# A change to a kernel

A Trainium2 kernel in Tile for eight cores. Each change is traced through the code before it is run; then its result is given, and at the end why.

## The inputs

From the reference program:

~~~python
D_MODEL = 1024
BATCH = 1
SEQ = 1024
DEPTH = 1
DEC_BATCH = 1
DEC_SEQ = 4096
PAST_LEN = 128
HEAD_DIM = 64
N_HEADS = 8
KV_HEADS = 2
GROUP = N_HEADS // KV_HEADS
D_ATTN = N_HEADS * HEAD_DIM
D_KV = KV_HEADS * HEAD_DIM
D_CONV = D_MODEL // 2
CONV_GROUPS = 8
D_MIX = D_ATTN + D_CONV
WINDOW = 128
BLOCK = 128
KEY_SPAN = BLOCK + 2 * WINDOW
CONV_K = 31
CONV_PAD = (CONV_K - 1) // 2
PROJ_WIDTH = D_ATTN + 2 * D_KV + D_ATTN + 2 * D_CONV + D_CONV
SPLITS = (D_ATTN, D_ATTN + D_KV, D_ATTN + 2 * D_KV, 2 * D_ATTN + 2 * D_KV,
          2 * D_ATTN + 2 * D_KV + 2 * D_CONV)
EPS = 1e-6
NEG = -1e30
kernel_name = "hymba_swa_conformer_encoder"
_drawn_inputs = setup_float32
def setup_float32(seed: int = 0) -> dict:
    key = jax.random.key(0)
    ks = jax.random.split(key, 12)
    f32 = jnp.float32
    x_prompt = jax.random.normal(ks[0], (BATCH, SEQ, D_MODEL), f32)
    x_sample = jax.random.normal(ks[1], (DEC_BATCH, DEC_SEQ, D_MODEL), f32)
    norm_g = 1.0 + 0.02 * jax.random.normal(ks[2], (DEPTH, D_MODEL), f32)
    w_in = jax.random.normal(ks[3], (DEPTH, D_MODEL, PROJ_WIDTH), f32) * D_MODEL ** -0.5
    attn_sink = 0.5 * jax.random.normal(ks[4], (DEPTH, N_HEADS), f32)
    dw_w = jax.random.normal(ks[5], (DEPTH, CONV_K, D_CONV), f32) * CONV_K ** -0.5
    dw_b = 0.02 * jax.random.normal(ks[6], (DEPTH, D_CONV), f32)
    conv_ln_g = 1.0 + 0.02 * jax.random.normal(ks[7], (DEPTH, D_CONV), f32)
    conv_ln_b = 0.02 * jax.random.normal(ks[8], (DEPTH, D_CONV), f32)
    w_out = jax.random.normal(ks[9], (DEPTH, D_MIX, D_MODEL), f32) * D_MIX ** -0.5
    final_g = 1.0 + 0.02 * jax.random.normal(ks[10], (D_MODEL,), f32)
    return {"x_prompt": x_prompt, "x_sample": x_sample, "norm_g": norm_g, "w_in": w_in,
            "attn_sink": attn_sink, "dw_w": dw_w, "dw_b": dw_b, "conv_ln_g": conv_ln_g,
            "conv_ln_b": conv_ln_b, "w_out": w_out, "final_g": final_g}
def setup_float32(seed=0):
    import zlib
    import numpy as np
    out = dict(_drawn_inputs(seed))
    spreads = {}
    factors = {'norm_g': 6.787,
     'attn_sink': 8.0,
     'dw_b': 18.662,
     'conv_ln_g': 34.932,
     'conv_ln_b': 35.617,
     'final_g': 8.497}
    for name, (base, spread) in spreads.items():
        noise = np.random.default_rng([zlib.crc32(name.encode()), seed]).standard_normal(out[name].shape)
        drawn = base * np.exp(spread * noise) if base else spread * noise
        out[name] = __import__('jax').numpy.asarray(drawn.astype(out[name].dtype))
    for name, factor in factors.items():
        out[name] = (out[name] * factor).astype(out[name].dtype)
    return out
def setup_inputs():
    return {k: jnp.asarray(v).astype(jnp.bfloat16) for k, v in setup_float32(0).items()}
~~~

## The kernel

This version passes the check below.

~~~python
import numpy as np
from concourse import bass, mybir
from concourse.libnrt import PhysicalAddress
from concourse.replica_groups import get_dma_mask_from_physical, logical_to_physical_core_id
BF = mybir.dt.bfloat16
F32 = mybir.dt.float32
ACT = mybir.ActivationFunctionType
ALU = mybir.AluOpType
D = 1024
NB = 5
T = NB * 128
EPS = 1e-6
SEG = (0, 544)
PADT = 704
GROUPS = [list(range(8))]
def input_shard_spec():
    ax = ("core_a", "core_b", "hbm")
    return {"x_prompt": (None, ax, None), "x_sample": (None, ax, None)}
def _tables():
    q = np.arange(128)[:, None]
    j = np.arange(384)[None, :]
    dist = np.abs(q - j + 128)
    far = np.where(dist <= 128, dist, 1e33).astype(np.float32)
    stack = (np.arange(128)[:, None] % 32 == np.arange(32)[None, :]).astype(np.float32)
    ident = np.eye(128, dtype=np.float32)
    edge = np.zeros((8, 2), np.float32)
    edge[0, 0] = 1e33
    edge[7, 1] = 1e33
    return ident, far, stack, edge
def kernel(tc, ins, outs):
    nc = tc.nc
    V, G, A, PE, SP = nc.vector, nc.gpsimd, nc.scalar, nc.tensor, nc.sync
    ident_np, far_np, stack_np, edge_np = _tables()
    ident_d = nc.inline_tensor(ident_np, "k_ident")
    far_d = nc.inline_tensor(far_np, "k_far")
    stack_d = nc.inline_tensor(stack_np, "k_stack")
    edge_d = nc.inline_tensor(edge_np, "k_edge")
    w_in = ins["w_in"][0]
    w_out_d = ins["w_out"][0]
    pid = nc.partition_id()
    from contextlib import ExitStack
    with ExitStack() as top:
        a = top.enter_context(tc.sbuf_pool(name="a", bufs=1))
        ov = top.enter_context(tc.sbuf_pool(name="ov", bufs=1))
        wk = top.enter_context(tc.sbuf_pool(name="wk", bufs=2))
        psum = top.enter_context(tc.psum_pool(name="ps", bufs=2))
        top.enter_context(tc.manual_schedule(engines={nc.gpsimd.engine}))
        x = a.tile([128, NB, D], BF, name="x")
        mixT = a.tile([128, 8, T], BF, name="mixT")
        w_out = a.tile([128, 8, D], BF, name="w_out")
        fg = a.tile([128, D], BF, name="fg")
        ident = a.tile([128, 128], BF, name="ident")
        mhalf = a.tile([128, 8], F32, name="mhalf")
        gate = a.tile([128, 8, T], BF, name="gate")
        qT = a.tile([128, 4, T], BF, name="qT")
        kv = a.tile([128, 2, 9, 128], BF, name="kv")
        h2 = a.tile([128, 4, PADT], BF, name="h2")
        def over(shape, dt, name, offset):
            return ov.tile(shape, dt, name=name, offset=offset)
        hT = over([128, 8, T], BF, "hT", 75264)
        identf = over([128, 128], F32, "identf", 74752)
        kvr = over([128, 10, 768], BF, "kvr", 54272)
        her = over([128, 10, 256], BF, "her", 16384)
        dw = over([32, 512], BF, "dw", 72704)
        V.memset(dw[:], 0.0)
        A.dma_start(out=identf[:], in_=ident_d[:, :])
        ng = a.tile([128, 8], BF, name="ng")
        G.dma_start(out=ng[:], in_=ins["norm_g"][0].rearrange("(k p) -> p k", p=128))
        for tb in range(4):
            SP.dma_start(out=x[:, tb, :], in_=ins["x_sample"][0, tb * 128:(tb + 1) * 128, :])
        SP.dma_start(out=x[:, 4, :], in_=ins["x_prompt"][0])
        w = {}
        offs = {"kv": (512, 256, 16384), "u": (1280, 1024, 0), "ga": (768, 512, 37888), "q": (0, 512, 21504),
                "gc": (2304, 512, 46080)}
        for name, (c0, n, off) in offs.items():
            w[name] = over([128, 8, n], BF, "w_" + name, off)
        pieces = [("q", 0, 512, 4), ("u", 512, 512, 2), ("u", 0, 512, 2), ("ga", 0, 512, 4),
                  ("gc", 0, 512, 8)]
        SP.dma_start(out=w["kv"][:], in_=w_in[:, 512:768].rearrange("(k p) n -> p k n", p=128))
        SP.dma_start(out=dw[0:31, :], in_=ins["dw_w"][0])
        prm = a.tile([128, 3, 4], BF, name="prm")
        for i, nm in enumerate(("dw_b", "conv_ln_g", "conv_ln_b")):
            SP.dma_start(out=prm[:, i, :], in_=ins[nm][0].rearrange("(b p) -> p b", p=128))
        sinkb = a.tile([128, 8], BF, name="sinkb")
        SP.dma_start(out=sinkb[:], in_=ins["attn_sink"][0:1, :].broadcast_to([128, 8]))
        stackf = a.tile([128, 32], F32, name="stackf")
        SP.dma_start(out=stackf[:], in_=stack_d[:, :])
        far = over([128, 384], F32, "far", 69632)
        SP.dma_start(out=far[:], in_=far_d[:, :])
        for name, h, m, kk in pieces:
            c0 = offs[name][0]
            for k in range(0, 8, kk):
                SP.dma_start(out=w[name][:, k:k + kk, h:h + m],
                             in_=w_in[k * 128:(k + kk) * 128, c0 + h:c0 + h + m].rearrange("(k p) n -> p k n", p=128))
        SP.dma_start(out=w_out[:], in_=w_out_d.rearrange("(k p) n -> p k n", p=128))
        V.memset(mhalf[:], -0.5)
        for s in (0, 9):
            V.memset(kvr[:, s, :], 0.0)
        V.memset(h2[:, :, 542:544], 0.0)
        V.memset(h2[:, :, 702:704], 0.0)
        he = a.tile([128, 4, 4, 16], BF, name="he")
        V.memset(he[:], 0.0)
        onesm = a.tile([128, 128], BF, name="onesm")
        V.memset(onesm[:], 1.0 / 512)
        ones1 = a.tile([128, 128], BF, name="ones1")
        V.memset(ones1[:], 1.0)
        V.tensor_copy(ident[:], identf[:])
        ngf = a.tile([128, 8], F32, name="ngf")
        V.tensor_copy(ngf[:], ng[:])
        ss = a.tile([128, NB], F32, name="ss")
        rr = a.tile([128, NB], F32, name="rr")
        kp = psum.tile([128, 512], F32, name="kp", tag="s", bufs=3)
        vp = psum.tile([128, 512], F32, name="vp", tag="s", bufs=3)
        kvp = psum.tile([128, 2, 128], F32, name="kvp", tag="s", bufs=3)
        xn, tp = {}, {}
        def square(tb):
            junk = wk.tile([128, D], BF, name="junk", tag="t1")
            A.activation(junk[:], x[:, tb, :], ACT.Square, scale=1.0 / 32, accum_out=ss[:, tb:tb + 1])
            G.tensor_scalar(ss[:, tb:tb + 1], ss[:, tb:tb + 1], EPS, 0.0, ALU.add, ALU.add)
            G.tensor_tensor(rr[:, tb:tb + 1], ss[:, tb:tb + 1], mhalf[:, 0:1], ALU.pow)
        def normed(tb):
            xn[tb] = wk.tile([128, D], BF, name="xn", tag="t2")
            V.tensor_scalar(xn[tb][:], x[:, tb, :], rr[:, tb:tb + 1], None, ALU.mult)
            tp[tb] = psum.tile([128, 8, 128], BF, name="tp", tag="t")
            for k in range(8):
                PE.transpose(tp[tb][:, k, :], xn[tb][:, k * 128:(k + 1) * 128], ident[:])
        def moved(tb):
            tok = slice(tb * 128, (tb + 1) * 128)
            V.tensor_tensor(hT[:, :, tok], tp[tb][:], ngf[:].unsqueeze(2).broadcast_to([128, 8, 128]), ALU.mult)
        def keys(tb):
            tok = slice(tb * 128, (tb + 1) * 128)
            ko = kp[:, tok] if tb < 4 else kvp[:, 0, :]
            vo = vp[:, tok] if tb < 4 else kvp[:, 1, :]
            for k in range(8):
                PE.matmul(ko, w["kv"][:, k, 0:128], hT[:, k, tok], start=k == 0, stop=k == 7)
            for k in range(8):
                PE.matmul(vo, hT[:, k, tok], w["kv"][:, k, 128:256], start=k == 0, stop=k == 7)
        with tc.manual_schedule(engines={nc.vector.engine, nc.tensor.engine}):
            for tb in range(NB):
                square(tb)
            normed(0)
            normed(1)
            for tb in range(NB):
                moved(tb)
                if tb + 2 < NB:
                    normed(tb + 2)
                keys(tb)
        A.copy(kv[:, 0, 1:5, :].rearrange("p b t -> p (b t)"), kp[:])
        A.copy(kv[:, 1, 1:5, :].rearrange("p b t -> p (b t)"), vp[:])
        A.copy(kv[:, :, 7, :], kvp[:])
        kve = a.tile([128, 2, 3, 128], BF, name="kve")
        edge = a.tile([128, 2], F32, name="edge")
        G.dma_start(out=edge[:], in_=edge_d[bass.ds(pid, 1), :].broadcast_to([128, 2]))
        G.dma_start(out=fg[:], in_=ins["final_g"][None, :].broadcast_to([128, D]))
        for e, s in enumerate((7, 4, 1)):
            V.tensor_copy(kve[:, :, e, :], kv[:, :, s, :])
        with tc.collective(replica_groups=GROUPS, shared_outs=[kvr[:]], sems=1) as cc:
            inc = cc.remote_dma_broadcast_einops(kvr[:, 1:9, :], kve[:].rearrange("p a b c -> p (a b c)"),
                                                 remote_sem=cc.sems[0], repeat="R p f -> S p R f")
            cc.wait_inc(cc.sems[0], inc, acquire=[kvr[:]])
        wq2 = over([128, 8, 4, 2, 64], BF, "wq2", 29696)
        for g in range(2):
            V.tensor_copy(wq2[:, :, :, g, :], w["q"][:, :, g * 256:(g + 1) * 256].rearrange("p k (i n) -> p k i n", i=4))
        prmf = a.tile([128, 3, 4], F32, name="prmf")
        hprm = a.tile([128, 3, 4], F32, name="hprm")
        sink = a.tile([128, 8], F32, name="sink")
        nsink = a.tile([128, 8], F32, name="nsink")
        stack = a.tile([128, 32], BF, name="stack")
        wst = a.tile([128, 16, 8], BF, name="wst")
        wc = a.tile([128, 128, 32], BF, name="wc")
        bias = [over([128, 8, 384], BF, "bias0", 85504), over([128, 8, 384], BF, "bias1", 91648),
                a.tile([128, 8, 384], BF, name="bias2"), a.tile([128, 8, 384], BF, name="bias3")]
        def build_bias(v):
            fv = far
            if v:
                fv = over([128, 384], F32, "farv%d" % v, 71168)
                G.tensor_copy(fv[:], far[:])
                if v & 1:
                    G.tensor_scalar(fv[:, 0:128], far[:, 0:128], edge[:, 0:1], 0.0, ALU.add, ALU.add)
                if v & 2:
                    G.tensor_scalar(fv[:, 256:384], far[:, 256:384], edge[:, 1:2], 0.0, ALU.add, ALU.add)
            for h in range(8):
                G.tensor_scalar(bias[v][:, h, :], fv[:], -(2.0 ** -(h + 1)), 0.0, ALU.mult, ALU.add)
        def params():
            V.tensor_copy(prmf[:], prm[:])
            V.tensor_scalar(hprm[:], prm[:], 0.5, None, ALU.mult)
            V.tensor_copy(sink[:], sinkb[:])
            V.tensor_scalar(nsink[:], sinkb[:], -1.0, None, ALU.mult)
            V.tensor_copy(stack[:], stackf[:])
            dwT = over([32, 16, 32], BF, "dwT", 73728)
            V.transpose(dwT[:].rearrange("p a b -> p (a b)"), dw[:])
            for j in range(4):
                V.tensor_scalar(wst[32 * j:32 * j + 32, :, :], dwT[:, :, j::4], 0.5, None, ALU.mult)
            G.tensor_tensor(wc[:], stack[:].unsqueeze(1).broadcast_to([128, 128, 32]),
                            wst[:].rearrange("p a k -> p (a k)").unsqueeze(2).broadcast_to([128, 128, 32]), ALU.mult)
            build_bias(0)
            build_bias(1)
        def banks(tags):
            while True:
                yield from tags
        def proj(wt, c0, big, small, wait=None):
            for k in range(8):
                lhsT = wt[:, k, c0:c0 + 128]
                PE.matmul(big, lhsT, hT[:, k, 0:512], start=k == 0, stop=k == 7)
                PE.matmul(small, lhsT, hT[:, k, 512:640], start=k == 0, stop=k == 7)
                yield
        BUFS = {"m": 2, "p": 1, "s": 3, "t": 2}
        def bank(tag):
            return psum.tile([128, 512], F32, name="bk_" + tag, tag=tag, bufs=BUFS[tag])
        def gates(nm, tags):
            pp = bank("p")
            o = 0 if nm == "ga" else 4
            for i in range(4):
                pb = bank(next(tags))
                yield from proj(w[nm], i * 128, pb[:], pp[:, i * 128:(i + 1) * 128])
                tg = wk.tile([128, 512], BF, name="tg")
                A.activation(tg[:], pb[:], ACT.Tanh, scale=0.5)
                V.scalar_tensor_tensor(gate[:, o + i, 0:512], tg[:], 1.0, pb[:], ALU.add, ALU.mult)
            tg = wk.tile([128, 512], BF, name="tg")
            A.activation(tg[:], pp[:], ACT.Tanh, scale=0.5)
            V.scalar_tensor_tensor(gate[:, o:o + 4, 512:640], tg[:].rearrange("p (i t) -> p i t", i=4), 1.0,
                                   pp[:].rearrange("p (i t) -> p i t", i=4), ALU.add, ALU.mult)
        def drain(gen):
            for _ in gen:
                pass
        tags = banks(("m", "t", "s"))
        params()
        qp = bank("p")
        for i in range(4):
            qb = bank(next(tags))
            drain(proj(wq2[:].rearrange("p k i g n -> p k (i g n)"), i * 128, qb[:], qp[:, i * 128:(i + 1) * 128]))
            A.mul(qT[:, i, 0:512], qb[:], 0.125)
        A.mul(qT[:, :, 512:640], qp[:].rearrange("p (i t) -> p i t", i=4), 0.125)
        bias_of = (bias[1], bias[0], bias[0], bias[2], bias[3])
        def attention(tb, fill, gated=True):
            bt = bias_of[tb]
            s0 = tb if tb < 4 else 6
            tok = slice(tb * 128, (tb + 1) * 128)
            nm_ = wk.tile([128, 8], F32, name="nm_")
            sm = wk.tile([128, 8], F32, name="sm")
            av = wk.tile([128, 8, 64], F32, name="av", bufs=1)
            def scores(i):
                ps = []
                for g in range(2):
                    sp_ = psum.tile([128, 384], F32, name="sp_", tag="s", bufs=3)
                    PE.matmul(sp_[:], qT[64 * g:64 * g + 64, i, tok],
                              kv[64 * g:64 * g + 64, 0, s0:s0 + 3, :].rearrange("p a t -> p (a t)"),
                              start=True, stop=True)
                    ps.append(sp_)
                out = []
                for g in range(2):
                    h = 4 * g + i
                    V.tensor_tensor_reduce(ps[g][:], ps[g][:], bt[:, h, :], -1.0, nsink[:, h:h + 1],
                                           ALU.add, ALU.min, nm_[:, h:h + 1])
                    p = wk.tile([128, 384], BF, name="p", bufs=4)
                    A.activation(p[:], ps[g][:], ACT.Exp, bias=nm_[:, h:h + 1], scale=-1.0, accum_out=sm[:, h:h + 1])
                    out.append(p)
                return out
            nxt = scores(0)
            yield fill
            for i in range(4):
                cur = nxt
                if i < 3:
                    nxt = scores(i + 1)
                yield fill
                ptv = psum.tile([128, 512], F32, name="ptv", tag="t", bufs=2)
                pt = ptv[:].bitcast(BF)
                for g in range(2):
                    for kb in range(3):
                        c = (g * 3 + kb) * 128
                        PE.transpose(pt[:, c:c + 128], cur[g][:, kb * 128:(kb + 1) * 128], ident[:])
                pts = wk.tile([128, 2, 3, 128], BF, name="pts")
                (V.tensor_copy if i % 2 else A.copy)(pts[:].rearrange("p g k t -> p (g k t)"), pt[:, 0:768])
                yield fill
                for g in range(2):
                    for kb in range(3):
                        PE.matmul(ptv[:, 384 + 64 * g:448 + 64 * g], pts[:, g, kb, :],
                                  kv[:, 1, s0 + kb, 64 * g:64 * g + 64], start=kb == 0, stop=kb == 2)
                A.copy(av[:, i::4, :], ptv[:, 384:512].rearrange("p (g d) -> p g d", g=2))
            es = wk.tile([128, 8], F32, name="es")
            V.tensor_tensor(es[:], nm_[:], sink[:], ALU.add)
            A.activation(es[:], es[:], ACT.Exp)
            den = wk.tile([128, 8], F32, name="den")
            V.tensor_tensor(den[:], es[:], sm[:], ALU.add)
            V.tensor_scalar(den[:], den[:], 0.5, None, ALU.mult)
            rd = wk.tile([128, 8], F32, name="rd")
            V.reciprocal(rd[:], den[:])
            ao = wk.tile([128, 8, 64], BF, name="ao")
            (V if tb in (0, 4) else G).tensor_tensor(ao[:], av[:], rd[:].unsqueeze(2).broadcast_to([128, 8, 64]), ALU.mult)
            yield 2 * fill
            aoT = psum.tile([128, 4, 128], BF, name="aoT", tag="t", bufs=2)
            for i in range(4):
                PE.transpose(aoT[:, i, :], ao[:].rearrange("p h d -> p (h d)")[:, i * 128:(i + 1) * 128], ident[:])
            if gated:
                V.tensor_tensor(mixT[:, 0:4, tok], aoT[:], gate[:, 0:4, tok], ALU.mult)
            else:
                V.tensor_copy(mixT[:, 0:4, tok], aoT[:])
        hc = over([128, 4, T], BF, "hc", 69632)
        def conv():
            pp = bank("p")
            for b in range(4):
                pb = bank("m")
                for k in range(8):
                    for q in range(4):
                        PE.matmul(pb[32 * q:32 * q + 32, :], wc[:, (4 * b + q) * 8 + k, :],
                                  st[:, b, q, 4 * k:4 * k + 512], start=k == 0, stop=k == 7, tile_position=(0, 32 * q))
                    for q in range(4):
                        PE.matmul(pp[32 * q:32 * q + 32, b * 128:(b + 1) * 128], wc[:, (4 * b + q) * 8 + k, :],
                                  st[:, b, q, 544 + 4 * k:544 + 4 * k + 128], start=k == 0, stop=k == 7,
                                  tile_position=(0, 32 * q))
                    if k % 2:
                        yield
                A.activation(hc[:, b, 0:512], pb[:], ACT.Identity, bias=prmf[:, 0, b:b + 1])
                A.activation(hc[:, b, 512:640], pp[:, b * 128:(b + 1) * 128], ACT.Identity, bias=prmf[:, 0, b:b + 1])
        rbs = a.tile([128, T], BF, name="rbs")
        def conv_norm():
            mb, mp = bank("m"), bank("t")
            for b in range(4):
                PE.matmul(mb[:], onesm[:], hc[:, b, 0:512], start=b == 0, stop=b == 3)
                PE.matmul(mp[:, 0:128], onesm[:], hc[:, b, 512:640], start=b == 0, stop=b == 3)
            yield
            V.tensor_tensor(hc[:, :, 512:640], hc[:, :, 512:640], mp[:, 0:128].unsqueeze(1).broadcast_to([128, 4, 128]),
                            ALU.subtract)
            sq = over([128, 4, T], BF, "sq", 33792)
            for b in range(4):
                V.tensor_tensor(hc[:, b, 0:512], hc[:, b, 0:512], mb[:], ALU.subtract)
                (A.activation(sq[:, b, :], hc[:, b, :], ACT.Square) if b % 2 == 0 else
                 G.tensor_tensor(sq[:, b, :], hc[:, b, :], hc[:, b, :], ALU.mult))
                for _ in range(4):
                    yield
            var = bank("t")
            for tb in range(NB):
                for b in range(4):
                    PE.matmul(var[:, tb:tb + 1], sq[:, b, tb * 128:(tb + 1) * 128], onesm[:, 0:1],
                              start=b == 0, stop=b == 3)
            ve = a.tile([128, NB], F32, name="ve")
            V.tensor_scalar(ve[:], var[:, 0:NB], EPS, None, ALU.add)
            rs = a.tile([128, NB], F32, name="rs")
            G.tensor_tensor(rs[:], ve[:], mhalf[:, 0:NB], ALU.pow)
            for _ in range(6):
                yield
            rb, rp = bank("m"), bank("t")
            for tb in range(NB):
                dg = wk.tile([128, 128], BF, name="dg")
                V.tensor_scalar(dg[:], ident[:], rs[:, tb:tb + 1], None, ALU.mult)
                PE.matmul(rb[:, tb * 128:(tb + 1) * 128] if tb < 4 else rp[:, 0:128], ones1[:], dg[:], start=True, stop=True)
            A.copy(rbs[:, 0:512], rb[:])
            A.copy(rbs[:, 512:640], rp[:, 0:128])
        def conv_out():
            for b in range(4):
                z0 = wk.tile([128, T], BF, name="z0", tag="t1")
                V.tensor_tensor(z0[:], hc[:, b, :], rbs[:], ALU.mult)
                tz = wk.tile([128, T], BF, name="tz", tag="t2")
                A.activation(tz[:], z0[:], ACT.Tanh, scale=hprm[:, 1, b:b + 1], bias=hprm[:, 2, b:b + 1])
                V.tensor_scalar(z0[:], z0[:], prmf[:, 1, b:b + 1], prmf[:, 2, b:b + 1], ALU.mult, ALU.add)
                V.tensor_tensor(z0[:], z0[:], gate[:, 4 + b, :], ALU.mult)
                V.scalar_tensor_tensor(mixT[:, 4 + b, :], tz[:], 1.0, z0[:], ALU.add, ALU.mult)
        ev = {1: (0, "e1"), 2: (16384, "e2"), 0: (32768, "e0"), 3: (49152, "e3"), 4: (65536, "e4")}
        cnt = [0]
        P2P = (1, 2, 0, 3, 4)
        last = ExitStack()
        slots = {}
        def open_last():
            for tb in P2P:
                slots[tb] = over([128, 8, D], BF, ev[tb][1], ev[tb][0])
            slots["cc"] = last.enter_context(tc.collective(replica_groups=GROUPS,
                                                           shared_outs=[slots[tb][:] for tb in P2P], sems=len(P2P)))
        def send(tb, o):
            if tb not in P2P:
                every = over([128, 8, D], BF, ev[tb][1], ev[tb][0])
                with tc.collective(replica_groups=GROUPS, shared_outs=[every[:]], sems=1) as cc:
                    inc = cc.remote_dma_broadcast_einops(every[:], o[:], remote_sem=cc.sems[0],
                                                         repeat="R p f -> S p R f")
                    cc.wait_inc(cc.sems[0], inc, acquire=[every[:]])
                return every
            every, cc = slots[tb], slots["cc"]
            sem = cc.sems[P2P.index(tb)]
            for arm in tc.SwitchCoreId([mybir.EngineType.Pool], n=128):
                rank = arm.logical % 8
                root = arm.logical - rank
                dst = [logical_to_physical_core_id(root + r, arm.node_id_4) for r in range(8)]
                to = PhysicalAddress.from_phys(dst[0], node_id=arm.node_id_4)
                masks = [get_dma_mask_from_physical(d, dst[0]) for d in dst]
                cc.remote_dma(every[:, rank, :], o[:], remote_sem=sem, pid=to.pnc, routing_id=to.rid,
                              dma_engine_mask=masks[rank])
                if rank == 0:
                    cc.wait_inc(sem, sum(m.bit_count() for m in masks), acquire=[every[:]])
            return every
        def output(tb):
            n_ = cnt[0] % 2
            cnt[0] += 1
            y = over([128, D], F32, "y%d" % tb, 85504 + 4096 * n_)
            o = over([128, D], BF, "o%d" % tb, 93696 + 2048 * n_)
            s2 = wk.tile([128, 4], F32, name="s2")
            for n in range(2):
                ps = bank("m")
                for k in range(8):
                    PE.matmul(ps[:], mixT[:, k, tb * 128:(tb + 1) * 128], w_out[:, k, n * 512:(n + 1) * 512],
                              start=k == 0, stop=k == 7)
                    yield
                half = slice(n * 512, (n + 1) * 512)
                V.scalar_tensor_tensor(y[:, half], ps[:], 0.25, x[:, tb, half], ALU.mult, ALU.add)
                junk = wk.tile([128, 512], BF, name="junk2")
                A.activation(junk[:], y[:, half], ACT.Square, scale=1.0 / 32, accum_out=s2[:, n:n + 1])
            V.tensor_scalar(s2[:, 2:3], s2[:, 0:1], s2[:, 1:2], EPS, ALU.add, ALU.add)
            G.tensor_tensor(s2[:, 3:4], s2[:, 2:3], mhalf[:, 0:1], ALU.pow)
            V.scalar_tensor_tensor(o[:], y[:], s2[:, 3:4], fg[:], ALU.mult, ALU.mult)
            every = send(tb, o)
            if tb < 4:
                dst = outs[1][0].rearrange("(r b p) f -> b p r f", r=8, b=4)[tb]
            else:
                dst = outs[0][0].rearrange("(r p) f -> p r f", r=8)
            SP.dma_start(out=dst, in_=every[:], cond=pid == 0)
        def mix(main, filler):
            for n in main:
                for _ in range(n):
                    next(filler, None)
        def both(g1, g2):
            live = [g1, g2]
            while live:
                for g in list(live):
                    if next(g, live) is live:
                        live.remove(g)
                    else:
                        yield 1
        def seq(*gens):
            for g in gens:
                for _ in g:
                    yield 1
        for s in (0, 9):
            V.memset(her[:, s, :], 0.0)
        def conv_in():
            for b in range(4):
                if b % 2 == 0:
                    pp = bank("p")
                    pv = pp[:].rearrange("p (b e t) -> p b e t", b=2, e=2)
                gb, vb = bank("m"), bank("m")
                yield from proj(w["u"], 512 + b * 128, gb[:], pv[:, b % 2, 0, :])
                tg = wk.tile([128, 512], BF, name="tg")
                A.activation(tg[:], gb[:], ACT.Tanh, scale=0.5)
                yield from proj(w["u"], b * 128, vb[:], pv[:, b % 2, 1, :])
                V.scalar_tensor_tensor(h2[:, b, 15:527], tg[:], 1.0, vb[:], ALU.add, ALU.mult)
                if b % 2:
                    tg = wk.tile([128, 512], BF, name="tg")
                    tp_ = tg[:, 0:256].rearrange("p (b t) -> p b t", b=2)
                    A.activation(tp_, pv[:, :, 0, :], ACT.Tanh, scale=0.5)
                    V.scalar_tensor_tensor(h2[:, b - 1:b + 1, 559:687], tp_, 1.0, pv[:, :, 1, :], ALU.add, ALU.mult)
            for e, o in enumerate((559, 15, 687 - 15, 527 - 15)):
                V.tensor_copy(he[:, :, e, 0:15], h2[:, :, o:o + 15])
        coll = ExitStack()
        cc = coll.enter_context(tc.collective(replica_groups=GROUPS, shared_outs=[her[:]], sems=1))
        f = conv_in()
        mix(attention(1, 3, False), f)
        mix(attention(2, 3, False), f)
        drain(f)
        inc = cc.remote_dma_broadcast_einops(her[:, 1:9, :], he[:].rearrange("p a b c -> p (a b c)"),
                                             remote_sem=cc.sems[0], repeat="R p f -> S p R f")
        cc.wait_inc(cc.sems[0], inc, acquire=[her[:]])
        coll.close()
        kvr6 = kvr[:].rearrange("p s (a e t) -> p s a e t", a=2, e=3)
        G.tensor_copy(kv[:, :, 0, :], kvr6[:, bass.ds(pid, 1), :, 1, :].squeeze(1))
        G.tensor_copy(kv[:, :, 6, :], kvr6[:, bass.ds(pid, 1), :, 0, :].squeeze(1))
        G.tensor_copy(kv[:, :, 5, :], kvr6[:, bass.ds(pid + 2, 1), :, 2, :].squeeze(1))
        G.tensor_copy(kv[:, :, 8, :], kvr6[:, bass.ds(pid + 2, 1), :, 0, :].squeeze(1))
        build_bias(2)
        build_bias(3)
        her6 = her[:].rearrange("p s (b e t) -> p s b e t", b=4, e=4)
        G.tensor_copy(h2[:, :, 544:559], her6[:, bass.ds(pid, 1), :, 2, 0:15].squeeze(1))
        G.tensor_copy(h2[:, :, 0:15], her6[:, bass.ds(pid, 1), :, 3, 0:15].squeeze(1))
        G.tensor_copy(h2[:, :, 687:702], her6[:, bass.ds(pid + 2, 1), :, 0, 0:15].squeeze(1))
        G.tensor_copy(h2[:, :, 527:542], her6[:, bass.ds(pid + 2, 1), :, 1, 0:15].squeeze(1))
        st = over([128, 4, 4, PADT], BF, "st", 0)
        for q in range(4):
            for j in range(4):
                (SP if j % 2 else G).dma_start(out=st[32 * j:32 * j + 32, :, q, 0:PADT - 3],
                              in_=h2[32 * q:32 * q + 32, :, j:j + PADT - 3])
        f = gates("ga", banks(("m",)))
        mix(attention(0, 3, False), f)
        drain(f)
        for tb in (1, 2, 0):
            tok = slice(tb * 128, (tb + 1) * 128)
            G.tensor_tensor(mixT[:, 0:4, tok], mixT[:, 0:4, tok], gate[:, 0:4, tok], ALU.mult)
        drain(conv())
        f = both(conv_norm(), gates("gc", banks(("m",))))
        mix(attention(3, 4), f)
        drain(f)
        conv_out()
        open_last()
        drain(output(1))
        f = output(2)
        mix(attention(4, 1), f)
        drain(f)
        for tb in (0, 3, 4):
            drain(output(tb))
        last.close()
~~~

## The check

Each version is built for the chip and then run in the instruction-level simulator with its race detector on. The run must end, and the outputs must be finite and agree with the reference within bounds. A version can fail by a data race, a semaphore race, a deadlock, NaN or inf, wrong values, a read of memory that it has not written, or a refusal by the build. The simulator fills memory that was never written with NaN and refuses most reads of bytes that still belong to an earlier tile. Tile gives a tile its slot at its first write; tiles of one tag take their slots in the order in which the code first writes them, while other ready work may be reordered; a deadlock over slots is found when the kernel is built.

## Change 1, to the kernel above

~~~diff
--- before.py
+++ after.py
@@ -135,7 +135,9 @@
                 PE.matmul(ko, w["kv"][:, k, 0:128], hT[:, k, tok], start=k == 0, stop=k == 7)
             for k in range(8):
                 PE.matmul(vo, hT[:, k, tok], w["kv"][:, k, 128:256], start=k == 0, stop=k == 7)
-        with tc.manual_schedule(engines={nc.vector.engine, nc.tensor.engine}):
+        dve_order = ExitStack()
+        dve_order.enter_context(tc.manual_schedule(engines={nc.vector.engine}))
+        with tc.manual_schedule(engines={nc.tensor.engine}):
             for tb in range(NB):
                 square(tb)
             normed(0)
@@ -149,18 +151,18 @@
         A.copy(kv[:, 1, 1:5, :].rearrange("p b t -> p (b t)"), vp[:])
         A.copy(kv[:, :, 7, :], kvp[:])
         kve = a.tile([128, 2, 3, 128], BF, name="kve")
+        for e, s in enumerate((7, 4, 1)):
+            V.tensor_copy(kve[:, :, e, :], kv[:, :, s, :])
+        wq2 = over([128, 8, 4, 2, 64], BF, "wq2", 29696)
+        for g in range(2):
+            V.tensor_copy(wq2[:, :, :, g, :], w["q"][:, :, g * 256:(g + 1) * 256].rearrange("p k (i n) -> p k i n", i=4))
         edge = a.tile([128, 2], F32, name="edge")
         G.dma_start(out=edge[:], in_=edge_d[bass.ds(pid, 1), :].broadcast_to([128, 2]))
         G.dma_start(out=fg[:], in_=ins["final_g"][None, :].broadcast_to([128, D]))
-        for e, s in enumerate((7, 4, 1)):
-            V.tensor_copy(kve[:, :, e, :], kv[:, :, s, :])
         with tc.collective(replica_groups=GROUPS, shared_outs=[kvr[:]], sems=1) as cc:
             inc = cc.remote_dma_broadcast_einops(kvr[:, 1:9, :], kve[:].rearrange("p a b c -> p (a b c)"),
                                                  remote_sem=cc.sems[0], repeat="R p f -> S p R f")
             cc.wait_inc(cc.sems[0], inc, acquire=[kvr[:]])
-        wq2 = over([128, 8, 4, 2, 64], BF, "wq2", 29696)
-        for g in range(2):
-            V.tensor_copy(wq2[:, :, :, g, :], w["q"][:, :, g * 256:(g + 1) * 256].rearrange("p k (i n) -> p k i n", i=4))
         prmf = a.tile([128, 3, 4], F32, name="prmf")
         hprm = a.tile([128, 3, 4], F32, name="hprm")
         sink = a.tile([128, 8], F32, name="sink")
@@ -191,10 +193,9 @@
             V.transpose(dwT[:].rearrange("p a b -> p (a b)"), dw[:])
             for j in range(4):
                 V.tensor_scalar(wst[32 * j:32 * j + 32, :, :], dwT[:, :, j::4], 0.5, None, ALU.mult)
+        def build_wc():
             G.tensor_tensor(wc[:], stack[:].unsqueeze(1).broadcast_to([128, 128, 32]),
                             wst[:].rearrange("p a k -> p (a k)").unsqueeze(2).broadcast_to([128, 128, 32]), ALU.mult)
-            build_bias(0)
-            build_bias(1)
         def banks(tags):
             while True:
                 yield from tags
@@ -225,6 +226,9 @@
                 pass
         tags = banks(("m", "t", "s"))
         params()
+        dve_order.close()
+        for v in range(3):
+            build_bias(v)
         qp = bank("p")
         for i in range(4):
             qb = bank(next(tags))
@@ -308,8 +312,7 @@
                         PE.matmul(pp[32 * q:32 * q + 32, b * 128:(b + 1) * 128], wc[:, (4 * b + q) * 8 + k, :],
                                   st[:, b, q, 544 + 4 * k:544 + 4 * k + 128], start=k == 0, stop=k == 7,
                                   tile_position=(0, 32 * q))
-                    if k % 2:
-                        yield
+                    yield
                 A.activation(hc[:, b, 0:512], pb[:], ACT.Identity, bias=prmf[:, 0, b:b + 1])
                 A.activation(hc[:, b, 512:640], pp[:, b * 128:(b + 1) * 128], ACT.Identity, bias=prmf[:, 0, b:b + 1])
         rbs = a.tile([128, T], BF, name="rbs")
@@ -346,15 +349,16 @@
                 PE.matmul(rb[:, tb * 128:(tb + 1) * 128] if tb < 4 else rp[:, 0:128], ones1[:], dg[:], start=True, stop=True)
             A.copy(rbs[:, 0:512], rb[:])
             A.copy(rbs[:, 512:640], rp[:, 0:128])
-        def conv_out():
+        def conv_out(t0, t1):
+            n = t1 - t0
             for b in range(4):
                 z0 = wk.tile([128, T], BF, name="z0", tag="t1")
-                V.tensor_tensor(z0[:], hc[:, b, :], rbs[:], ALU.mult)
+                V.tensor_tensor(z0[:, 0:n], hc[:, b, t0:t1], rbs[:, t0:t1], ALU.mult)
                 tz = wk.tile([128, T], BF, name="tz", tag="t2")
-                A.activation(tz[:], z0[:], ACT.Tanh, scale=hprm[:, 1, b:b + 1], bias=hprm[:, 2, b:b + 1])
-                V.tensor_scalar(z0[:], z0[:], prmf[:, 1, b:b + 1], prmf[:, 2, b:b + 1], ALU.mult, ALU.add)
-                V.tensor_tensor(z0[:], z0[:], gate[:, 4 + b, :], ALU.mult)
-                V.scalar_tensor_tensor(mixT[:, 4 + b, :], tz[:], 1.0, z0[:], ALU.add, ALU.mult)
+                A.activation(tz[:, 0:n], z0[:, 0:n], ACT.Tanh, scale=hprm[:, 1, b:b + 1], bias=hprm[:, 2, b:b + 1])
+                V.tensor_scalar(z0[:, 0:n], z0[:, 0:n], prmf[:, 1, b:b + 1], prmf[:, 2, b:b + 1], ALU.mult, ALU.add)
+                (G if b % 2 else V).tensor_tensor(z0[:, 0:n], z0[:, 0:n], gate[:, 4 + b, t0:t1], ALU.mult)
+                V.scalar_tensor_tensor(mixT[:, 4 + b, t0:t1], tz[:, 0:n], 1.0, z0[:, 0:n], ALU.add, ALU.mult)
         ev = {1: (0, "e1"), 2: (16384, "e2"), 0: (32768, "e0"), 3: (49152, "e3"), 4: (65536, "e4")}
         cnt = [0]
         P2P = (1, 2, 0, 3, 4)
@@ -364,28 +368,28 @@
             for tb in P2P:
                 slots[tb] = over([128, 8, D], BF, ev[tb][1], ev[tb][0])
             slots["cc"] = last.enter_context(tc.collective(replica_groups=GROUPS,
-                                                           shared_outs=[slots[tb][:] for tb in P2P], sems=len(P2P)))
+                                                           shared_outs=[slots[tb][:] for tb in P2P], sems=len(P2P) + 1))
         def send(tb, o):
-            if tb not in P2P:
-                every = over([128, 8, D], BF, ev[tb][1], ev[tb][0])
-                with tc.collective(replica_groups=GROUPS, shared_outs=[every[:]], sems=1) as cc:
-                    inc = cc.remote_dma_broadcast_einops(every[:], o[:], remote_sem=cc.sems[0],
-                                                         repeat="R p f -> S p R f")
-                    cc.wait_inc(cc.sems[0], inc, acquire=[every[:]])
-                return every
             every, cc = slots[tb], slots["cc"]
-            sem = cc.sems[P2P.index(tb)]
             for arm in tc.SwitchCoreId([mybir.EngineType.Pool], n=128):
                 rank = arm.logical % 8
                 root = arm.logical - rank
                 dst = [logical_to_physical_core_id(root + r, arm.node_id_4) for r in range(8)]
                 to = PhysicalAddress.from_phys(dst[0], node_id=arm.node_id_4)
                 masks = [get_dma_mask_from_physical(d, dst[0]) for d in dst]
-                cc.remote_dma(every[:, rank, :], o[:], remote_sem=sem, pid=to.pnc, routing_id=to.rid,
-                              dma_engine_mask=masks[rank])
                 if rank == 0:
-                    cc.wait_inc(sem, sum(m.bit_count() for m in masks), acquire=[every[:]])
+                    cc.wait_entry_barrier(synchronizes=[every[:]])
+                for sem, rows in parts(tb):
+                    if rank:
+                        cc.remote_dma(every[rows, rank, :], o[rows, :], remote_sem=cc.sems[sem], pid=to.pnc,
+                                      routing_id=to.rid, dma_engine_mask=masks[rank])
+                    else:
+                        cc.wait_inc(cc.sems[sem], sum(m.bit_count() for m in masks[1:]), acquire=[every[rows]])
             return every
+        def parts(tb):
+            if tb == P2P[-1]:
+                return [(len(P2P) - 1, slice(0, 64)), (len(P2P), slice(64, 128))]
+            return [(P2P.index(tb), slice(0, 128))]
         def output(tb):
             n_ = cnt[0] % 2
             cnt[0] += 1
@@ -410,7 +414,9 @@
                 dst = outs[1][0].rearrange("(r b p) f -> b p r f", r=8, b=4)[tb]
             else:
                 dst = outs[0][0].rearrange("(r p) f -> p r f", r=8)
-            SP.dma_start(out=dst, in_=every[:], cond=pid == 0)
+            SP.dma_start(out=dst[:, 0, :], in_=o[:], cond=pid == 0)
+            for _, rows in parts(tb):
+                SP.dma_start(out=dst[rows, 1:8, :], in_=every[rows, 1:8, :], cond=pid == 0)
         def mix(main, filler):
             for n in main:
                 for _ in range(n):
@@ -451,7 +457,9 @@
         cc = coll.enter_context(tc.collective(replica_groups=GROUPS, shared_outs=[her[:]], sems=1))
         f = conv_in()
         mix(attention(1, 3, False), f)
+        build_wc()
         mix(attention(2, 3, False), f)
+        build_bias(3)
         drain(f)
         inc = cc.remote_dma_broadcast_einops(her[:, 1:9, :], he[:].rearrange("p a b c -> p (a b c)"),
                                              remote_sem=cc.sems[0], repeat="R p f -> S p R f")
@@ -462,8 +470,6 @@
         G.tensor_copy(kv[:, :, 6, :], kvr6[:, bass.ds(pid, 1), :, 0, :].squeeze(1))
         G.tensor_copy(kv[:, :, 5, :], kvr6[:, bass.ds(pid + 2, 1), :, 2, :].squeeze(1))
         G.tensor_copy(kv[:, :, 8, :], kvr6[:, bass.ds(pid + 2, 1), :, 0, :].squeeze(1))
-        build_bias(2)
-        build_bias(3)
         her6 = her[:].rearrange("p s (b e t) -> p s b e t", b=4, e=4)
         G.tensor_copy(h2[:, :, 544:559], her6[:, bass.ds(pid, 1), :, 2, 0:15].squeeze(1))
         G.tensor_copy(h2[:, :, 0:15], her6[:, bass.ds(pid, 1), :, 3, 0:15].squeeze(1))
@@ -480,13 +486,15 @@
         for tb in (1, 2, 0):
             tok = slice(tb * 128, (tb + 1) * 128)
             G.tensor_tensor(mixT[:, 0:4, tok], mixT[:, 0:4, tok], gate[:, 0:4, tok], ALU.mult)
-        drain(conv())
-        f = both(conv_norm(), gates("gc", banks(("m",))))
-        mix(attention(3, 4), f)
+        f = conv()
+        mix(attention(3, 3), f)
         drain(f)
-        conv_out()
+        drain(both(conv_norm(), gates("gc", banks(("m",)))))
+        conv_out(128, 384)
         open_last()
         drain(output(1))
+        conv_out(384, 640)
+        conv_out(0, 128)
         f = output(2)
         mix(attention(4, 1), f)
         drain(f)
~~~

### Trace

1. Hunks in order.
 - The vector manual order now runs from `square` to the end of `params()`; the PE manual order covers the loop only.
 - The `kve` and `wq2` copies move before the `edge`/`fg` loads and the collective.
 - `wc` becomes `build_wc()`. `build_bias(0..2)` follow `dve_order.close()`, and `build_bias(3)` follows attention(2).
 - `conv` yields on every k: 32 yields.
 - `conv_out(t0, t1)` works on token ranges, with the gate product on G for odd b.
 - The last collective has 6 semaphores instead of 5.
 - `send` makes rank 0 wait for the entry barrier and send nothing; tile 4 is split into two halves of 64 rows.
 - `output` stores slot 0 from `o` and slots 1 to 7 from `every`.
 - conv is mixed with attention(3), and conv_norm with gates("gc") runs afterwards.
 - `conv_out(128, 384)` stands before `open_last()`; `conv_out(384, 640)` and `conv_out(0, 128)` stand after `output(1)`.

2. Vector order. In code order V runs moved/normed for tb 0..4, then `kve`, `wq2`, the `prmf` group, `V.transpose` and the `wst` writes. `kve` needs `A.copy(kv...)`, which needs `kp`, `vp` and `kvp` from PE, whose inputs are earlier `moved` results. `wq2` needs only the load of `w["q"]`. Nothing V waits for depends on a later V instruction, so this order has no cycle. Closing `dve_order` after the PE context has already exited leaves `top` untouched.

3. Bytes of `wq2`: 29696 to 37888. `w_q` ends at 29696 and `w_ga` starts at 37888. Writing it sooner displaces nobody.

4. Bias builds. `farv1`, `farv2` and `farv3` share 71168 to 72704, each following the last reader of the previous one on the same Pool queue, with Tile adding the dependences. `far` (69632 to 71168) is still held, because `hc` is first written in conv, after `build_bias(3)`. `edge` is loaded before all of them. `bias2` and `bias3` are tiles of pool `a`, so nothing is overlaid.

5. `build_wc`. `wst` and `stack` are written in `params()`. `wc` is first read in conv. On Pool it stands between the `ao` product of attention(1) and that of attention(2); it waits only for V work already issued. Closed by `params()` preceding both.

6. conv with attention(3). attention(3, 3) yields 3 + 4·6 + 6 = 33 steps; conv needs 32 plus its end. Conv takes tags `m` and `p`, attention takes `s` and `t`. No shared tag, hence no slot cycle. Attention(3) reads kv slots 3, 4 and 5, and slot 5 was filled from `kvr6` earlier. `bias[2]` exists.

7. conv_norm with gates("gc"). Tag `m` sees mb, pb0, pb1, pb2, rb, pb3 in two banks. pb1 can take pb0's bank after its tanh and product, and mb is freed by the four V subtractions, which need no later bank. Tag `t` is used by conv_norm alone. `sq` at 33792 to 38912 overlays `wq2` and `w_ga`, both finished. Closed.

8. Send. Does the count match? Rank 0 waits `sum(m.bit_count() for m in masks[1:])`, and ranks 1 to 7 each issue one `remote_dma` per part with `masks[rank]`. Tile 4 uses semaphores 4 and 5, with 6 declared. Slot 0 of `every` is never written, but `every[rows, 1:8, :]` and `o[:]` replace its read. `parts` is defined after `send` but before any call. Whether a 64-row transfer posts the same count per mask bit is not printed; the Trainium skill does not say for this call.

9. Output ranges. output(1) reads mixT columns 128:256, covered by conv_out(128, 384). output(2) reads 256:384, covered too. Tiles 3, 4 and 0 come after the other two calls. `tz`, `z0` and `gate` slices all have width n: 256, 256 and 128.

10. What does the moved `conv_out` still read after `open_last()`? `hc = over([128, 4, T], BF, "hc", 69632)` holds 4·640·2 = 5120 bytes: 69632 to 74752. `ev` gives `4: (65536, "e4")`, and `[128, 8, D]` in BF is 16384 bytes: 65536 to 81920. So `hc` lies wholly inside `e4`. In the earlier code every read of `hc` came before `open_last()`; now `V.tensor_tensor(z0[:, 0:n], hc[:, b, t0:t1], ...)` for 384:640 and 0:128 comes after.

11. When is `e4` claimed? `open_last()` opens one collective with `shared_outs=[slots[tb][:] for tb in P2P]`. A shared output must be free on this core before peers may write it, so entry claims all five slots, `e4` included. `e4` needs `hc` released, and that release depends on all readers of `hc`, including the two later calls. V is no longer under manual order, so could its reads simply run early, ahead of the entry?

12. Running conv_out(384, 640) by hand. `z0` has tag `t1` in `wk`, two slots.
 - b=0: `z0` slot 0, all on V and A; it is released.
 - b=1: `z0` slot 1; its gate product is `G.tensor_tensor` because b is odd.
 - b=2: slot 0 again.
 - b=3: needs slot 1, which is released only after that G product and the following V operation.
 So the `hc` read at b=3 waits for a Pool instruction of b=1.

13. Where is that Pool instruction? Pool is under `manual_schedule` for the whole kernel, so code order holds: open_last's entry, output(1)'s `ALU.pow`, then send(1) with `wait_entry_barrier(synchronizes=[every[:]])` or `remote_dma`, then the G product of conv_out(384, 640). send(1) waits for the entry barrier; the barrier needs `e4` free; `e4` needs the b=3 read of `hc`; that needs the G product, queued behind send(1). The ring closes. If the entry's ready signal itself sits on Pool, the ring is shorter still. conv_out(0, 128) adds a second ring through its own b=1.

14. Could the entry claim buffers one at a time? `synchronizes=[every[:]]` names only `e1`, so a signal per buffer is conceivable and would let send(1) go on. The builder's handling of `tc.collective` is not printed. But there is one `tc.collective` opening for all five buffers, and with a ready signal in Pool order even a separate one for `e4`, issued at `open_last()`, stalls ahead of the G product.

15. Weighing. Steps 2 to 9 close apart from the unseen count of a 64-row transfer. The overlay of `hc` by `e4`, together with the odd-b product on an in-order Pool queue, makes a cycle over slots that the build would find before any run. If the claim were not tied to `hc`, the alternative would be a read of bytes owned by `e4`, or a pass if the claim is delayed to the `acquire`. The forecast is a deadlock over the slot of `e4`.

Verdict before the run: it deadlocks (chance of passing: 24 in 100).

### Result

The version deadlocked.

~~~text
concourse.bass_interp.DeadlockException: Deadlock detected!
Tile e4_1733 (needed by I-1734, InstRemoteDMABroadcastHostgenTriggerAnt from kernel.py::370) is waiting for a slot of tag 'offset=65536 bytes=16384 bufs=1 align_bytes=32' of pool 'ov' (bufs=1); live tiles on the bytes of that tag's free slots: hc_499.
Tile bk_m_2449 (needed by I-2450, InstMatmult from kernel.py::402) is waiting for a slot of tag 'm' of pool 'ps' (bufs=2); all of that tag's slots are held by bk_m_2272, bk_m_2284.
Tile z0_1941 (needed by I-1942, InstTensorTensor from kernel.py::356) is waiting for a slot of tag 't1' of pool 'wk' (bufs=2); all of that tag's slots are held by z0_1920, z0_1934.
If the tiles on a line above must be live at the same time, raise bufs= for their tag or give some of them another tag.
If tiles on the same bytes must be live at the same time, give one of them other bytes, for example with offset= or a larger ring window.
Core 0, ins I-1735, InstRegisterAlu from kernel.py::370 deadlocked waiting for instruction I-1734, InstRemoteDMABroadcastHostgenTriggerAnt from kernel.py::370 to start in instruction I-1735
Core 0, ins I-1764, InstTensorTensor from kernel.py::410 deadlocked waiting for instruction I-1735, InstRegisterAlu from kernel.py::370 to start in instruction I-1764
Core 0, ins I-1765, InstTensorScalarPtr from kernel.py::411 deadlocked waiting for instruction I-1764, InstTensorTensor from kernel.py::410 to complete in instruction I-1765
Core 0, ins I-1766, BassTileSwitchBlock from kernel.py::374 deadlocked waiting for instruction I-1765, InstTensorScalarPtr from kernel.py::411 to complete in instruction I-1766
Core 0, ins I-1766, BassTileSwitchBlock from kernel.py::374 deadlocked waiting for instruction I-1734, InstRemoteDMABroadcastHostgenTriggerAnt from kernel.py::370 to complete in instruction I-1766
[cut]
~~~

## Trying a fix

Steps 10 to 13 found it: I-1734 needs e4_1733 over hc_499 and queues ahead of the late odd-b G products. By creation spacing z0_1920 and z0_1934 are likely b=1 and b=3 of `conv_out(384, 640)`, and z0_1941 `conv_out(0, 128)`. Late products need V.

~~~diff
--- before.py
+++ after.py
@@ -358,5 +358,5 @@
                 A.activation(tz[:, 0:n], z0[:, 0:n], ACT.Tanh, scale=hprm[:, 1, b:b + 1], bias=hprm[:, 2, b:b + 1])
                 V.tensor_scalar(z0[:, 0:n], z0[:, 0:n], prmf[:, 1, b:b + 1], prmf[:, 2, b:b + 1], ALU.mult, ALU.add)
-                (G if b % 2 else V).tensor_tensor(z0[:, 0:n], z0[:, 0:n], gate[:, 4 + b, t0:t1], ALU.mult)
+                (G if b % 2 and t0 == 128 else V).tensor_tensor(z0[:, 0:n], z0[:, 0:n], gate[:, 4 + b, t0:t1], ALU.mult)
                 V.scalar_tensor_tensor(mixT[:, 4 + b, t0:t1], tz[:, 0:n], 1.0, z0[:, 0:n], ALU.add, ALU.mult)
         ev = {1: (0, "e1"), 2: (16384, "e2"), 0: (32768, "e0"), 3: (49152, "e3"), 4: (65536, "e4")}
~~~

Only `conv_out(128, 384)`, which precedes `open_last()`, keeps its product on G. The late calls then need V and A alone, both outside manual order, so every read of `hc` can finish and free 69632 to 74752 while Pool waits for `e4`. No bytes, slots or semaphore counts change. What remains is a fault that the deadlock hid, chiefly in the 64-row sends, whose increments per mask bit have not yet been exercised; a pass is more likely. Chance of passing: 77 in 100.

The patched version passed the check.

The run confirms that with both late calls' odd products on V the build finds no deadlock, and that the 64-row sends pass; it was not run on a chip. The patch cures the fault for the check and gives up Pool's share of four gate products. "Late products need V" is too strong: running both late calls before `open_last()` would also break the ring, at the price of the deferral. By the code, though no run here tries it, the two odd products of `conv_out(0, 128)` could also stay on G once those of `conv_out(384, 640)` are on V: its four reads of `hc` would then wait for no Pool product.

## Why change 1 failed

The deciding rule, from the message and the code: a collective's trigger takes, when it issues, the bytes of all its shared outputs that nothing has written before it, here of all five, the last tile's included, and Pool keeps code order. In the passing kernel all of `conv_out()` came before `open_last()` and its product was on V, so no read of `hc` waited for an instruction behind the trigger.

On a chip. The build stops while the instructions are being ordered, so no program exists and nothing reaches a chip.

The trace in hindsight. Steps 10 and 11 and the Pool order given in step 13 decided it: `hc` inside e4, live past `open_last()`, with a Pool product behind the collective.

Step 12 is false at "b=3: needs slot 1": b=2 releases its slot without Pool, so b=3 can take that one, and its read of `hc` does not wait for the Pool instruction of b=1. The blocked read is b=0 of `conv_out(0, 128)`, once b=1 and b=3 hold both slots. Step 13 inherits the slip in "that needs the G product", said of the b=3 read, and is false in "a second ring through its own b=1": taken alone, that call reads `hc` in all four trips without a Pool product.

Steps 13 and 14 left the entry's engine and per-buffer claiming open; I-1734 settles both. Step 8's doubt over 64-row counts is settled for the simulator only, as the patched version keeps those lines and passes.

To carry over. When readers of an overlaid buffer move past the opening of a collective, compare its bytes with every `shared_outs` range. Then check whether any of those reads is itself queued behind that opening on a manually ordered engine, or needs, through its data or through slot reuse, an instruction that is.
